# A change to a kernel

A Trainium2 kernel in raw Bass. Each change is traced through the code before it is run; then its result is given, and at the end why.

## The inputs

From the reference program:

~~~python
D_MODEL = 1024
BATCH = 1
SEQ = 256
DEPTH = 2
GRID_W = 64
CTX_LEN = 256
HEAD_DIM = 64
MIX_WIDTH = 1024
N_MOD = 9
FFN_HIDDEN = 2816
NORM_EPS = 1e-6
FOURIER_GROUPS = 4
FOURIER_WIDTH = FOURIER_GROUPS * HEAD_DIM
GLA_HEADS = 6
GLA_DK = 64
GLA_DV = 128
GLA_GATE_RANK = 16
GLA_TAU = 16.0
GLA_CHUNK = 64
CONV_GROUPS = 4
CONV_WIDTH = CONV_GROUPS * HEAD_DIM
CONV_TAPS = 3
DIFF_HEADS = 6
DIFF_DV = 2 * HEAD_DIM
Q_BLOCK = 128
ROPE_THETA = 10000.0
ROPE_AXIS_DIM = HEAD_DIM // 2
N_EVEN = (DEPTH + 1) // 2
N_ODD = DEPTH // 2
EVEN_SPLITS = (FOURIER_WIDTH, GLA_HEADS * GLA_DK, GLA_HEADS * GLA_DK, GLA_HEADS * GLA_DV, GLA_HEADS * GLA_DV, GLA_GATE_RANK, GLA_GATE_RANK)
EVEN_IN = sum(EVEN_SPLITS)
ODD_SPLITS = (CONV_WIDTH, CONV_WIDTH, CONV_WIDTH, DIFF_HEADS * 2 * HEAD_DIM, DIFF_HEADS * 2 * HEAD_DIM, DIFF_HEADS * DIFF_DV)
ODD_IN = sum(ODD_SPLITS)
N_MIXERS = 2
RET_QK_DIM = 256
RET_HEADS = D_MODEL // RET_QK_DIM
RET_V_DIM = 2 * RET_QK_DIM
RET_CHUNK = 128
def setup_inputs(seed=0):
    out = dict(first_inputs(seed))
    for name, value in second_inputs(seed + 1).items():
        if name != "x":
            out[name + "_2"] = value
    return out
def setup_inputs(seed=0):
    import zlib
    import numpy as np
    out = dict(_drawn_inputs(seed))
    spreads = {}
    factors = {'ada_b': 2.928,
     'norm_ffn1': 4.454,
     'norm_ffn2': 4.954,
     'gla_gate_b': 6.765,
     'gla_norm': 5.666,
     'conv_b': 187.438,
     'lambda_q1': 8.0,
     'lambda_k1': 8.0,
     'lambda_q2': 3.47,
     'diff_norm': 25.463,
     'rel_bias_2': 5.267}
    for name, (base, spread) in spreads.items():
        noise = np.random.default_rng([zlib.crc32(name.encode()), seed]).standard_normal(out[name].shape)
        drawn = base * np.exp(spread * noise) if base else spread * noise
        out[name] = jnp.asarray(drawn.astype(out[name].dtype))
    for name, factor in factors.items():
        out[name] = (out[name] * factor).astype(out[name].dtype)
    return out
~~~

## The kernel

This version passes the check below. Parts that the changes do not touch are left out, as marked.

~~~python
import math
from contextlib import ExitStack
import numpy as np
import concourse.bass as bass
from concourse import mybir
P = 128
F32 = mybir.dt.float32
F32R = mybir.dt.float32r
ALU = mybir.AluOpType
ACT = mybir.ActivationFunctionType
AX = mybir.AxisListType.X
D = 1024
KC = D // P
T = 256
TB = T // P
# ... lines 16 to 19 left out
EPS_LN = 1e-5
# ... lines 21 to 42 left out
XN, MID, TEMPS, WORK = 0, 32768, 90496, 106880
# ... lines 44 to 47 left out
        self.name, self.sem, self.step, self.value, self.at = name, sem, step, 0, {}
# ... lines 49 to 51 left out
    def then_inc(self, signal, *events):
        signal.value += signal.step
        for event in events:
            assert self.ins is None or signal.at[event] == signal.value, (signal.name, event)
            assert self.ins is not None or event not in signal.at, (signal.name, event)
            signal.at[event] = signal.value
        if self.ins is not None:
            self.ins.then_inc(signal.sem, signal.step)
# ... lines 60 to 65 left out
    def wait_ge(self, signal, event):
        if self.eng is None:
            return
        n = signal.at[event]
        if n > self.waited.get(signal.name, 0):
            self.eng.wait_ge(signal.sem, n)
            self.waited[signal.name] = n
    def matmul(self, out, lhsT, rhs, start, stop, loose=False):
        return Issued(self.eng and self.eng.matmul(out, lhsT, rhs, start=start, stop=stop, skip_group_check=loose))
    def transpose(self, out, in_):
        return Issued(self.eng and self.eng.transpose(out, in_, self.k.ident[:, :]))
    def activation(self, out, in_, func, scale=1.0, bias=0.0, accum=None):
        if accum is None:
            return Issued(self.eng and self.eng.activation(out, in_, func, bias=bias, scale=scale))
        return Issued(self.eng and self.eng.activation(out, in_, func, bias=bias, scale=scale, accum_out=accum))
    def tensor_tensor(self, out, a, b, op):
        return Issued(self.eng and self.eng.tensor_tensor(out, a, b, op))
# ... lines 83 to 86 left out
    def scalar_tensor_tensor(self, out, a, s, b, op0, op1):
        return Issued(self.eng and self.eng.scalar_tensor_tensor(out, a, s, b, op0, op1))
# ... lines 89 to 100 left out
    def bank(self, name, signal, event, hold=False, of=None):
        if of is not None:
            b = of[self.turns.get(of, 0) % len(of)]
            self.turns[of] = self.turns.get(of, 0) + 1
        else:
            while self.turn in self.holds:
                self.turn = (self.turn + 1) % 8
            b = self.turn
            self.turn = (b + 1) % 8
        if hold:
            self.holds.add(b)
        if b in self.used:
            self.wait_ge(*self.used[b])
        self.used[b] = (signal, event)
        self.k.bank_at[name] = b
        return self.k.psum[b]
# ... lines 117 to 128 left out
        at = (layer * MODS + part) * KC
        return self.mod_t[:, at:at + KC, :]
    def place(self, name, at, shape, dtype=F32):
        key = (name, at)
        if key not in self.placed:
            self.placed[key] = self.nc.alloc_sbuf_tensor_at(name, shape, dtype, offset=self.work + at)
        return self.placed[key]
    def out_of(self, name):
        return self.psum[self.bank_at[name]]
# ... lines 138 to 141 left out
def take(e, name, w, k0, kn, c0, cn, split=True, book=False):
# ... lines 143 to 146 left out
        u.name, u.index, u.kn, u.cn, u.split = name, len(k.stream), kn, cn, split
        u.src = w[k0 * P:(k0 + kn) * P, c0:c0 + cn].rearrange("(k p) c -> p k c", p=P)
# ... lines 149 to 187 left out
def dve_split(e, name, ahead=2):
    k = e.k
    end = min(k.units[name].turn + ahead + 1, len(k.split))
    while e.splits < end:
        u = k.split[e.splits]
        e.wait_ge(k.w_hi, u.index)
        e.tensor_tensor(u.lo_flat, u.raw_flat, u.hi_flat.bitcast(F32), ALU.subtract).then_inc(k.w_lo, u.index)
        e.splits += 1
# ... lines 196 to 202 left out
def project(e, u, c, x, n, bank, ks=range(KC), k0=0, start=True, stop=True):
    for kk in ks:
        wait_operand(e, x, kk)
        last = product3(e, bank[:, 0:n], u.hi[:, kk - k0, c:c + P], u.lo[:, kk - k0, c:c + P], x.hi[:, kk, 0:n],
                        x.lo[:, kk, 0:n], start and kk == ks[0], stop and kk == ks[-1])
    return last
def project_first(e, us, x, n, names, taken, aside={}, order=range(KC)):
# ... lines 210 to 219 left out
    for kk in order[1:]:
        if kk in aside:
            aside[kk](e)
        wait_operand(e, x, kk)
        for i in range(4):
            u, c = us[i // 2], (i % 2) * P
            last = product3(e, banks[i][:, 0:n], u.hi[:, kk, c:c + P], u.lo[:, kk, c:c + P], x.hi[:, kk, 0:n],
# ... lines 227 to 230 left out
def project_rows(e, u, x, tb, bank):
    for kk in range(KC):
        wait_operand(e, x, kk)
        last = product3(e, bank[:, 0:256], x.hi[:, kk, tb * P:(tb + 1) * P], x.lo[:, kk, tb * P:(tb + 1) * P],
# ... lines 235 to 238 left out
        bank = e.bank(names[q], *taken[q])
        project(e, u, q * P, x, n, bank).then_inc(e.k.product, names[q])
    u.last = names[1]
# ... lines 242 to 249 left out
    layer, at = divmod(i, MODS * 4)
    u = take(e, ("ada", i), k.io["ada_w"][layer], 0, KC, at * 256, 256, split=False)
    e.wait_ge(k.scalar, "cs")
    bank = e.bank(("ada", part), k.scalar, ("ada", part), hold=True) if c == 0 else k.out_of(("ada", part))
    for kk in range(KC):
        g = kk % 4
        mm = e.matmul(bank[32 * g:32 * g + 32, 0:256], k.cs[:, kk, 6 - 2 * c:38 - 2 * c], u.raw[:, kk, :], c == 0 and kk < 4,
                      c == 3 and kk >= 4, loose=True)
        if kk >= 4:
            mm.then_inc(k.product, ("ada", i, kk))
    u.last = ("ada", i, KC - 1)
# ... lines 261 to 269 left out
    bank = e.bank(("fold", part), k.vector, ("mod", part))
# ... lines 271 to 273 left out
        mm = e.matmul(bank[:, 8 * j:8 * j + 8], k.ada_rows[:, part % 2, j * P:(j + 1) * P], k.fold[:, :], True, True)
# ... lines 275 to 300 left out
    at = part * KC
# ... lines 302 to 343 left out
    for kk in range(1, KC - 1):
# ... lines 345 to 354 left out
def act_std(e, name, ncol, width, eps, stat, done):
    k = e.k
    e.wait_ge(k.product, done)
    e.activation(k.rs[:, 0:ncol], stat[:, 0:ncol], ACT.Sqrt, scale=1.0 / width,
                 bias=k.eps[:, 0:1] if eps == EPS_RMS else k.eps[:, 1:2]).then_inc(k.scalar, ("std", name))
def dve_diags(e, name, ncol):
    k = e.k
    e.wait_ge(k.scalar, ("std", name))
    e.reciprocal(k.rs2[:, 0:ncol], k.rs[:, 0:ncol]).then_inc(k.vector, ("rstd", name))
# ... lines 364 to 370 left out
def pe_keep_busy(e, n):
    k = e.k
    bank = e.bank("spare", None, None)
    del e.used[k.bank_at["spare"]]
    for _ in range(n):
        e.matmul(bank[:, 0:P], k.ident[:, :], k.ones[:, :], True, True)
def pe_rms_rows(e, nid, n, taken):
    k = e.k
    stat = e.bank(("stat", nid), k.scalar, ("std", nid))
    if e.ada_next >= ADA_STEPS:
        pe_keep_busy(e, 5)
    e.wait_ge(k.pooled, ("sum", nid, KC - 2))
    for tb in range(n // P):
        e.matmul(stat[:, tb:tb + 1], k.acc[:, tb * P:(tb + 1) * P], k.ones[:, 0:1], tb == 0, False, loose=True)
    e.wait_ge(k.scalar, ("square", nid, KC - 1))
    for tb in range(n // P):
        mm = e.matmul(stat[:, tb:tb + 1], k.sq[:, (KC - 1) % 2, tb * P:(tb + 1) * P], k.ones[:, 0:1], False, True, loose=True)
    mm.then_inc(k.product, ("stat", nid))
# ... lines 389 to 397 left out
def act_prenorm(e, nid, n, layer, part, first):
# ... lines 399 to 403 left out
    last = n // T - 1
    for kk in range(KC):
        for c in range(n // T):
            cs = slice(c * T, (c + 1) * T)
            e.wait_ge(k.vector, ("scaled", nid, kk, c))
            ins = e.activation(k.x.hi[:, kk, cs], k.tmp[:, kk % 2, cs], ACT.Identity, bias=k.mod(layer, part)[:, kk, c:c + 1])
            done = [("part", nid, kk, c)] + [(("x", nid), "hi", kk)] * (c == last)
            ins.then_inc(k.scalar, *done)
        if kk == 1:
            act_split(e, first, ahead=1)
def dve_prenorm(e, nid, n, layer, part, gain, first):
# ... lines 415 to 420 left out
    e.scalar_tensor_tensor(k.coef[:, :, :], k.mod(layer, part + 1), 1.0, g, ALU.add, ALU.mult).then_inc(
# ... lines 422 to 425 left out
    def scaled(kk):
# ... lines 427 to 429 left out
        for c in range(n // T):
            cs = slice(c * T, (c + 1) * T)
            done = [("scaled", nid, kk, c)] + [("scaled", nid, kk)] * (c == n // T - 1)
            e.scalar_tensor_tensor(k.tmp[:, kk % 2, cs], k.hT[:, kk, cs], k.coef[:, kk, c:c + 1], rows[:, cs],
                                   ALU.mult, ALU.mult).then_inc(k.vector, *done)
    scaled(0)
    for kk in range(KC):
# ... lines 437 to 448 left out
def dve_gate(e, stage, layer, part, factor):
# ... lines 450 to 452 left out
    e.tensor_scalar(k.gate[:, :, :], k.mod(layer, part), factor, ALU.mult).then_inc(k.vector, ("gate", stage))
def dve_gated(e, stage, half, kk, name, done, n):
    k = e.k
    bank = k.out_of(name)
    e.wait_ge(k.product, done)
    e.wait_ge(k.vector, ("gate", stage))
# ... lines 459 to 462 left out
    ins.then_inc(k.vector, ("h", stage, half, kk))
NORMED_BY = {"c0": 0, "att_out": 1, "c1": 2}
def dve_residual(e, stage, half, kk, name, done, first):
    k = e.k
    bank = k.out_of(name)
    e.wait_ge(k.product, done)
    if half == first:
        if stage in NORMED_BY:
            e.wait_ge(k.pooled, ("normed", NORMED_BY[stage], kk))
        ins = e.scalar_tensor_tensor(k.hT[:, kk, 0:T], k.hT[:, kk, 0:T], ALPHA, bank[:, 0:T], ALU.mult, ALU.add)
    else:
        e.wait_ge(k.vector, ("h", stage, half - 1, kk))
        ins = e.tensor_tensor(k.hT[:, kk, 0:T], k.hT[:, kk, 0:T], bank[:, 0:T], ALU.add)
# ... lines 476 to 483 stand in the diff
                k.pooled, ("total", which, kk))
        else:
            e.tensor_copy(k.acc[:, 0:T], k.hT[:, 0, 0:T]).then_inc(k.pooled, ("total", which, 0))
# ... lines 487 to 490 left out
def out_name(f, half, m):
    return (f, "out", half, m)
def pe_ffn(e, f, w_in, w_out, x, n, between, gate):
    k, e.ada_owed = e.k, True
    for half, (j0, jn) in enumerate(HALVES):
        for j in range(j0, j0 + jn, 2):
            names = [in_name(f, j, base, q) for base in range(2) for q in range(2)]
            taken = [(k.scalar, (f, "silu", j, q)) for q in range(2)] + [(k.vector, (f, "gated", j, q)) for q in range(2)]
# ... lines 499 to 503 left out
            else:
                for base in range(2):
                    u = take(e, (f, "in", j, base), w_in, 0, KC, base * FFN + j * P, 256)
                    pe_pair(e, u, x, n, names[2 * base:2 * base + 2], taken[2 * base:2 * base + 2])
            between(e)
# ... lines 509 to 511 left out
        for c in range(KC // 2):
            names = [out_name(f, half, 2 * c + q) for q in range(2)]
            banks = [e.bank(names[q], k.vector, ("h", f, half, 2 * c + q)) for q in range(2)]
            for part in range(2):
                u = take(e, (f, "out", half, c, part), w_out, j0 + part * hk, hk, c * 256, 256)
                for q in range(2):
                    project(e, u, q * P, hid, n, banks[q], range(part * hk, part * hk + hk), part * hk, part == 0,
# ... lines 519 to 524 stand in the diff
        e.wait_ge(k.product, in_name(f, j, 0, q))
        if j:
            e.wait_ge(k.vector, (f, "gated", j - 2, q))
        e.activation(k.sg[:, q, 0:n], k.out_of(in_name(f, j, 0, q))[:, 0:n], ACT.Silu).then_inc(k.scalar, (f, "silu", j, q))
    def hid_hi(half, j0, j, q):
        hid = hidden(k, (f, half))
        e.wait_ge(k.vector, (f, "gated", j, q))
        if half:
            e.wait_ge(k.product, (out_name(f, 0, KC - 1), 1))
        e.activation(hid.hi[:, j - j0 + q, 0:n], k.tmp[:, q, 0:n], ACT.Copy).then_inc(k.scalar, (hid.tag, "hi", j - j0 + q))
    for half, (j0, jn) in enumerate(HALVES):
        for j in range(j0, j0 + jn, 2):
# ... lines 537 to 544 left out
                act_split(e, (f, "in", j, 1))
                hid_hi(half, j0, j, 0)
                hid_hi(half, j0, j, 1)
            between(e)
# ... lines 549 to 555 stand in the diff
            between(e)
def dve_ffn(e, f, n, between, gate, update):
    k, e.ada_owed = e.k, True
    def gated(half, j0, j, q):
# ... lines 560 to 562 left out
        if j == 0 and f in NORMED_BY:
            e.wait_ge(k.pooled, ("normed", NORMED_BY[f], KC - 1))
# ... lines 565 to 567 left out
        e.tensor_tensor(k.tmp[:, q, 0:n], k.out_of(in_name(f, j, 1, q))[:, 0:n], k.sg[:, q, 0:n], ALU.mult).then_inc(
            k.vector, (f, "gated", j, q))
        e.wait_ge(k.scalar, (hid.tag, "hi", j - j0 + q))
        e.tensor_tensor(hid.lo[:, j - j0 + q, 0:n], k.tmp[:, q, 0:n], hid.hi[:, j - j0 + q, 0:n].bitcast(F32),
                        ALU.subtract).then_inc(k.vector, (hid.tag, "lo", j - j0 + q))
    for half, (j0, jn) in enumerate(HALVES):
        for j in range(j0, j0 + jn, 2):
            dve_split(e, (f, "in", j, 0))
            if j:
                dve_split(e, (f, "in", j, 1))
            gated(half, j0, j, 0)
            gated(half, j0, j, 1)
            between(e)
# ... lines 581 to 586 stand in the diff
            update(e, half, 2 * c + 1, out_name(f, half, 2 * c + 1), (out_name(f, half, 2 * c + 1), 1))
            between(e)
def pe_tiles(e, s, w, cols, x, n, taken, between, aside={}, order=range(KC)):
    names = [(s, c, q) for c in cols for q in range(2)]
    us = [take(e, (s, c), w, 0, KC, c, 256) for c in cols[0:2]]
    project_first(e, us, x, n, names[0:4], [taken(i) for i in range(4)], aside, order)
    between(e)
    for a, c in enumerate(cols[2:], 2):
        u = take(e, (s, c), w, 0, KC, c, 256)
        pe_pair(e, u, x, n, names[2 * a:2 * a + 2], [taken(2 * a), taken(2 * a + 1)])
        between(e)
def over_tiles(e, s, cols, split, out, between):
# ... lines 599 to 607 left out
MIX_COLS = [0, 256, 512, 768]
def pe_mix_out(e, s, w, x, n, between, aside={}):
    e.ada_owed = True
    pe_tiles(e, s, w, MIX_COLS, x, n, lambda i: (e.k.vector, ("h", s, 1, i)), between, aside)
def act_mix_out(e, s, between, after):
    e.ada_owed = True
    over_tiles(e, s, MIX_COLS, act_split, lambda i, name: after(e, 1, i), between)
def dve_mix_out(e, s, between, update):
    e.ada_owed = True
    over_tiles(e, s, MIX_COLS, dve_split, lambda i, name: update(e, 1, i, name, name), between)
def pe_deep_out(e, s, w, x, n):
    k = e.k
    for c in range(KC // 2):
        names = [(s, 256 * c, q) for q in range(2)]
        banks = [e.bank(names[q], k.vector, ("h", s, 1, 2 * c + q)) for q in range(2)]
        for k0 in (0, KC):
            u = take(e, (s, c, k0), w, k0, KC, c * 256, 256)
            for q in range(2):
# ... lines 626 to 675 stand in the diff
        if split:
            e.activation(k.x2.hi[:, kk, 0:T], k.tmp[:, kk % 2, 0:T], ACT.Identity, bias=bias).then_inc(
                k.scalar, (("ln", which), "hi", kk))
        else:
            e.activation(k.hT[:, kk, 0:T], k.tmp[:, kk % 2, 0:T], ACT.Identity, bias=bias).then_inc(
                k.scalar, ("normed", which, kk))
# ... lines 682 to 697 stand in the diff
                e.wait_ge(k.vector, (("ln", which), "lo", kk - 2))
            else:
                e.wait_ge(k.scalar, ("normed", which, kk - 2))
        e.scalar_tensor_tensor(k.tmp[:, kk % 2, 0:T], k.hT[:, kk, 0:T], gain, rows[:, 0:T], ALU.mult, ALU.mult).then_inc(
            k.vector, ("scaled", "ln", which, kk))
        if split:
# ... lines 704 to 715 stand in the diff
    return ap.rearrange("p (a b) -> p a b", b=1)
class Even:
    def __init__(self, k):
# ... lines 719 to 731 left out
        two, last = k.place("gla_att", XN, [P, 2, 2, n]), k.place("gla_st2", XN + 8192, [P, 2, 7, P])
# ... lines 733 to 746 left out
        at = 64 * (par ^ hl)
# ... lines 748 to 750 left out
EVEN_OUT, EVEN_HEADS = (0, 1, 2, 3), (4, 5, 6, 7)
FOURIER = [(c, s) for c in range(2) for s in range(2)]
def sp_even_early(e):
    k = e.k
    t = Even(k)
    e.wait_ge(k.pooled, "gw_zeros")
# ... lines 757 to 773 left out
    bank = e.bank("even_g", k.scalar, "zg")
    project(e, u, 0, x, n, bank).then_inc(k.product, "even_g")
    u.last = "even_g"
    for i, c0 in enumerate(EVEN_ROWS):
        u = take(e, ("even", c0), w, 0, KC, c0, 256)
        for tb in range(4):
            bank = e.bank(("even", c0, tb), k.vector, ("rows", c0, tb))
            project_rows(e, u, x, tb, bank).then_inc(k.product, ("even", c0, tb))
        u.last = ("even", c0, 3)
# ... lines 783 to 803 left out
        bank = e.bank(("gates", m, d), k.vector, ("biased", m, d))
# ... lines 805 to 808 left out
    bank = e.bank(("four_d", c), k.scalar, ("four_y", c))
# ... lines 810 to 813 left out
        for tb in range(2):
# ... lines 815 to 822 left out
def pe_pair_inside(e, t, m):
    k = e.k
    for d in range(2):
        bank = e.bank(("keys", m, d), k.scalar, ("ksn", m, d))
        e.wait_ge(k.vector, ("ks", m, d))
        for tb in range(4):
            mm = e.transpose(bank[:, tb * P:(tb + 1) * P], t.ks[:, m, d, tb * P:(tb + 1) * P])
        mm.then_inc(k.product, ("keys", m, d))
    for d in range(2):
        e.wait_ge(k.pooled, ("kd", m, d))
        e.wait_ge(k.vector, ("qd", m, d))
        banks = [e.bank(("inside", m, d, hl), k.vector, ("min", m, d, hl)) for hl in range(2)]
        for tb in range(4):
# ... lines 836 to 857 left out
        for tb in range(4):
# ... lines 859 to 879 left out
        bank = e.bank(("gla_turn", hd), k.vector, ("gla_y", hd), of=EVEN_HEADS)
        e.wait_ge(k.vector, ("normed", "gla", hd))
        for tb in range(4):
            mm = e.transpose(bank[:, tb * P:(tb + 1) * P], t.turned(hd)[:, tb * P:(tb + 1) * P])
        mm.then_inc(k.product, ("gla_turn", hd))
def pe_even_out(e):
# ... lines 886 to 888 left out
    taken = lambda i: (k.vector, ("h", s, 1, i), False, EVEN_OUT if i < 4 else None)
# ... lines 890 to 979 left out
        for tb in range(4):
# ... lines 981 to 998 left out
        at = c0 - 1024
        for tb in range(4):
# ... lines 1001 to 1150 left out
    bank = e.bank(("rope", tag, i), k.vector, ("rope_sin", tag, i))
# ... lines 1152 to 1183 left out
        self.sq = k.place("df_sq", MID + 48192, [P, P])
# ... lines 1185 to 1192 left out
ODD_OUT, ODD_CHUNKS = (4, 5, 6, 7), (2, 3, 4, 5, 6, 7, 0, 1)
# ... lines 1194 to 1221 left out
        bank = e.bank((s, col, j), k.scalar, ("raw", "odd", i))
        project(e, u, j * P, x, n, bank).then_inc(k.product, (s, col, j))
        u.last = (s, col, j)
# ... lines 1225 to 1228 left out
        c, tb = divmod(b, 4)
# ... lines 1230 to 1232 left out
        bank = e.bank(("odd_v", c, tb), k.vector, ("odd_v", c, tb), of=ODD_V)
# ... lines 1234 to 1257 left out
def pe_odd_out(e):
    k, s = e.k, ("mix", 1)
    e.ada_owed = True
    taken = lambda i: (k.vector, ("h", s, 1, i), False, ODD_OUT if i < 4 else None)
# ... lines 1262 to 1273 left out
    bank = e.bank(("diff_turn", i), k.scalar, ("aT", i), of=ODD_TURN)
    e.wait_ge(k.vector, ("diff_a", i))
    for kb in range(4):
        mm = e.transpose(bank[:, kb * P:(kb + 1) * P], t.e[:, i % t.NS, 0, kb * P:(kb + 1) * P])
# ... lines 1278 to 1281 left out
    g, at = divmod(i, 4)
    bank = e.bank(("diff_o", g), k.vector, ("diff_normed", 4 * g + 3), of=ODD_SUM) if at == 0 else k.out_of(("diff_o", g))
# ... lines 1284 to 1286 left out
        mm = e.matmul(bank[:, at * P:(at + 1) * P], t.aT[:, i % t.NS, kb, :], t.v[:, kb, hd * P:(hd + 1) * P], kb == 0, kb == 3)
# ... lines 1288 to 1290 left out
    bank = e.bank(("diff_f", g), k.vector, (("mix", 1), "lo", 3 + 2 * g), of=ODD_SCORES)
    for i in range(4 * g, 4 * g + 4):
        e.wait_ge(k.vector, ("diff_normed", i))
        mm = e.transpose(bank[:, (i % 4) * P:(i % 4 + 1) * P], t.o[:, i, :])
# ... lines 1295 to 1309 left out
        bank = k.out_of((*name, j))
# ... lines 1311 to 1377 left out
def dve_odd(e):
# ... lines 1379 to 1397 left out
    def spread(g):
# ... lines 1399 to 1404 left out
    def normed(g):
        js = slice(4 * g, 4 * g + 4)
        e.wait_ge(k.scalar, ("diff_std", g))
        e.reciprocal(t.norm[:, 2, js], t.norm[:, 1, js]).then_inc(k.vector, ("diff_rstd", g))
        e.wait_ge(k.vector, ("diff_rstd", g))
        e.tensor_tensor(t.norm[:, 2, js], t.norm[:, 2, js], t.sc[:, js, 6], ALU.mult).then_inc(k.vector, ("diff_scale", g))
        e.wait_ge(k.vector, ("diff_scale", g))
        for i in range(4 * g, 4 * g + 4):
            e.tensor_scalar(t.o[:, i, :], k.out_of(("diff_o", g))[:, (i % 4) * P:(i % 4 + 1) * P], t.norm[:, 2, i:i + 1],
                            ALU.mult).then_inc(k.vector, ("diff_normed", i))
# ... lines 1415 to 1422 left out
        c, tb = divmod(b, 4)
# ... lines 1424 to 1498 left out
class Retention:
# ... lines 1500 to 1510 left out
        self.S = k.place("rt_S", XN + 16384, [P, RET_HEADS, 384])
        self.y = k.place("rt_y", XN + 22528, [P, 2, TB, RET_DV])
        self.sq = k.place("rt_sq", XN + 30720, [P, RET_DV])
        self.out = Operand("ret", k.place("rt_hi", MID, [P, 16, T], F32R), k.place("rt_lo", MID + 32768, [P, 16, T], F32R))
        self.dst = [(self.q if m < 8 else self.k)[:, m % 8, :] for m in range(16)]
    def sums(self, hd, tb=None):
        return self.sc[:, hd, 0, :] if tb is None else self.sc[:, hd, 0, tb:tb + 1]
    def neg_mean(self, hd, tb=None):
        return self.sc[:, hd, 1, :] if tb is None else self.sc[:, hd, 1, tb:tb + 1]
    def spread(self, hd, tb=None):
        return self.sc[:, hd, 2, :] if tb is None else self.sc[:, hd, 2, tb:tb + 1]
    def rstd(self, hd, tb=None):
# ... lines 1523 to 1549 left out
        for tb in range(TB):
            bank = e.bank(("ret_v", c, tb), k.vector, ("ret_v", c, tb))
            project_rows(e, u, x, tb, bank).then_inc(k.product, ("ret_v", c, tb))
        u.last = ("ret_v", c, 1)
# ... lines 1554 to 1567 left out
    bank = e.bank(("ret_s", hd), k.vector, ("ret_S", hd))
    e.wait_ge(k.vector, ("turned", "ret", 15))
    for jb, (i0, i1, at) in enumerate(((0, T, 0), (P, T, T))):
# ... lines 1571 to 1579 left out
    bank = e.bank(("ret_o", hd, 0), k.scalar, ("ret_y", hd, 0))
    e.matmul(bank[:, :], t.S[:, hd, 0:P], t.v[:, 0, vs], True, True).then_inc(k.product, ("ret_o", hd, 0))
    bank = e.bank(("ret_o", hd, 1), k.scalar, ("ret_y", hd, 1))
# ... lines 1583 to 1587 left out
        bank = e.bank(("ret_t", hd, i), k.vector, ("ret_gated", hd, i))
# ... lines 1589 to 1604 left out
        for tb in range(TB):
# ... lines 1606 to 1612 left out
        for tb in range(TB):
# ... lines 1614 to 1618 left out
        e.activation(t.rstd(hd), t.spread(hd), ACT.Sqrt, scale=1.0 / RET_DV, bias=k.eps[:, 1:2]).then_inc(
            k.scalar, ("ret_std", hd))
# ... lines 1621 to 1662 left out
        for tb in range(TB):
# ... lines 1664 to 1689 left out
        for tb in range(TB):
# ... lines 1691 to 1732 left out
        at = (2 if r == 0 else 0) + h
        return self.sc[:, p, at:at + 1]
    def den(self, p, r, h=None):
        at = 6 if r == 0 else 4
        return self.sc[:, p, at:at + 2] if h is None else self.sc[:, p, at + h:at + h + 1]
    def inv(self, p, r, h=None):
        at = 10 if r == 0 else 8
# ... lines 1740 to 1747 left out
    at = 3 * (s // 2) + 2 * (s % 2)
    return ATT_V[at:at + 2 - s % 2] if s < Dilated.PAIRS else []
def sp_bias_tables(e):
    k = e.k
    t = Dilated(k)
    e.wait_ge(k.product, (out_name("c0", 1, KC - 1), 1))
# ... lines 1754 to 1761 left out
def sp_bias_windows(p):
    def issue(e):
# ... lines 1764 to 1766 left out
        e.wait_ge(k.pooled, ("normed", 1, KC - 1))
# ... lines 1768 to 1772 left out
def pe_dilated(e, x):
# ... lines 1774 to 1790 left out
    def values_unit(u):
        j, g = u
        unit = take(e, ("att_v", j, g), w, 0, KC, 6144 + 1024 * g + 256 * j, 256)
        bank = e.bank(("att_v", j, g), k.vector, ("att_v", j, g), of=ATT_SUM)
        for tb in range(TB):
            last = project_rows(e, unit, x, tb, bank[:, 256 * tb:256 * tb + 256])
        last.then_inc(k.product, ("att_v", j, g))
        unit.last = ("att_v", j, g)
    for s in range(t.PAIRS):
# ... lines 1800 to 1808 left out
        if s:
            pe_att_turn1(e, t, s - 1, 2)
        if len(units) > 1:
# ... lines 1812 to 1817 stand in the diff
    def last_but_one(e):
        pe_att_values(e, t, t.PAIRS - 2)
        for r in range(3):
# ... lines 1821 to 1827 stand in the diff
    banks = [[e.bank(("att_s", p, h, i), k.vector, ("att_sum", p, h, i), of=ATT_SCORES) for h in range(2)] for i in range(2)]
    e.wait_ge(k.scalar, ("att", 1, 23))
    for g in range(3):
# ... lines 1831 to 1845 left out
def pe_att_turn1(e, t, p, r):
    k = e.k
    bank = e.bank(("att_t", p, r), k.scalar, ("pT", p, r), of=ATT_TURN)
    for i in range(2):
        h, g = divmod(2 * r + i, 3)
        e.wait_ge(k.pooled, ("att_p", p, 1, h))
# ... lines 1852 to 1854 left out
def pe_att_turn0(e, t, p):
    k = e.k
    for h in range(2):
        bank = e.bank(("att_t", p, 3 + h), k.scalar, ("pT", p, 3 + h), of=ATT_TURN)
        e.wait_ge(k.pooled, ("att_p", p, 0, h))
# ... lines 1860 to 1864 left out
    bank = e.bank(("att_o", p), k.vector, ("att", "lo", p), of=ATT_SUM)
# ... lines 1866 to 1876 left out
def act_dilated(e):
    k = e.k
    t = Dilated(k)
    def out(part):
        def copy(i, name):
# ... lines 1882 to 1884 left out
            e.activation((t.k if part else t.q)[:, i, :], k.out_of(name)[:, 0:T], ACT.Copy).then_inc(
# ... lines 1886 to 1892 left out
    def turned(p, r):
        bank = k.out_of(("att_t", p, r))
# ... lines 1895 to 1897 left out
        if r < 3:
            e.activation(t.pT[:, 2 * r:2 * r + 2, 1:3, :], bank[:, :].rearrange("p (a b c) -> p a b c", a=2, b=2),
                         ACT.Copy).then_inc(k.scalar, ("pT", p, r))
        else:
            at = 3 * (r - 3)
            e.activation(t.pT[:, at:at + 3, 0, :], bank[:, 0:3 * P].rearrange("p (a b) -> p a b", a=3), ACT.Copy).then_inc(
# ... lines 1904 to 1906 left out
    for s in range(t.PAIRS + 2):
# ... lines 1908 to 1914 left out
        if s >= 2:
# ... lines 1916 to 1918 left out
            e.activation(t.out.hi[:, s - 2, :], k.out_of(("att_o", s - 2))[:, 0:T], ACT.Copy).then_inc(
# ... lines 1920 to 1930 left out
def dve_dilated(e):
# ... lines 1932 to 1935 left out
    for g in range(3):
        e.wait_ge(k.product, ("bias_rows", g))
        e.tensor_tensor(t.wide[:, g, :], k.out_of(("bias_rows", g))[0:16, 0:384], t.mk[:, g, :], ALU.add).then_inc(
# ... lines 1939 to 2014 left out
def pe_start(e, x):
# ... lines 2016 to 2022 left out
    stat = e.bank(("stat", 0), k.scalar, ("std", 0))
    e.wait_ge(k.vector, ("first_sum", KC - 1))
    for tb in range(n // P):
        mm = e.matmul(stat[:, tb:tb + 1], k.acc[:, tb * P:(tb + 1) * P], k.ones[:, 0:1], True, True)
# ... lines 2027 to 2030 left out
        bank = e.bank(("start", c), k.scalar, ("start", c))
        e.wait_ge(k.scalar, "cs")
        for at, i in enumerate((4 + c, c)):
# ... lines 2034 to 2042 left out
        bank = e.bank(("start_fold", c), k.vector, ("first_mod", c))
# ... lines 2044 to 2049 left out
    taken = [(k.scalar, ("a0", "silu", 0, q)) for q in range(2)] + [(k.vector, ("a0", "gated", 0, q)) for q in range(2)]
    def products(kk, tiles):
        wait_operand(e, x, kk)
        for i in tiles:
            u, c = us[i // 2], (i % 2) * P
            last = product3(e, banks[i][:, 0:n], u.hi[:, kk, c:c + P], u.lo[:, kk, c:c + P], x.hi[:, kk, 0:n],
# ... lines 2056 to 2075 left out
def act_start(e):
    k, n = e.k, 2 * T
    for kk in range(KC):
# ... lines 2079 to 2086 left out
    for c in range(4):
# ... lines 2088 to 2090 left out
        e.activation(k.ada_rows[:, c % 2, :], k.out_of(("start", c))[:, 0:256], ACT.Copy).then_inc(k.scalar, ("start", c))
        e.wait_ge(k.vector, ("first_mod", c))
        for kk in range(2 * c, 2 * c + 2):
            e.wait_ge(k.vector, ("scaled", 0, kk))
# ... lines 2095 to 2099 left out
def dve_start(e):
    k, n = e.k, 2 * T
    for kk in range(1, KC):
# ... lines 2103 to 2105 left out
        e.tensor_tensor(k.acc[:, 0:n], k.acc[:, 0:n], k.sq[:, kk % 2, 0:n], ALU.add).then_inc(k.vector, ("first_sum", kk))
    dve_diags(e, 0, n // P)
    dve_split(e, START[0], ahead=0)
    dve_split(e, START[1], ahead=0)
# ... lines 2110 to 2117 left out
    for c in range(4):
# ... lines 2119 to 2121 left out
        for part in (1, 0):
            bias = k.small("ada_b", part * KC + 2 * c, part * KC + 2 * c + 2).rearrange("p (k o) -> p k o", o=1)
            e.tensor_tensor(k.mod(0, part)[:, chunks, :], sums[:, :, 1 - part, :], bias.broadcast_to([P, 2, 2]), ALU.add).then_inc(
# ... lines 2125 to 2127 left out
        e.scalar_tensor_tensor(k.coef[:, chunks, :], k.mod(0, 1)[:, chunks, :], 1.0, gain, ALU.add, ALU.mult).then_inc(
# ... lines 2129 to 2132 left out
        for kk in range(2 * c, 2 * c + 2):
# ... lines 2134 to 2140 left out
            ins.then_inc(k.vector, ("scaled", 0, kk))
            low(kk)
    e.ada_next = 8
def pe_program(e):
    k, io = e.k, e.k.io
    e.wait_ge(k.load("ident"), "ident")
    e.wait_ge(k.load("small"), "small")
    e.wait_ge(k.pooled, "one")
# ... lines 2149 to 2174 left out
def act_program(e):
    k = e.k
    e.wait_ge(k.load("small"), "small")
    e.wait_ge(k.pooled, "cs_zeros")
    e.activation(k.cs[:, :, 6:8], k.small("cond").rearrange("p (k c) -> p k c", c=2), ACT.Silu).then_inc(k.scalar, "cs")
    for l, n2 in ((0, 2 * T), (1, T)):
# ... lines 2181 to 2194 left out
        act_mix_out(e, ("mix", l), act_ada_step, after(("mix", l), nid + 2, n2, 1))
        act_prenorm(e, nid + 2, n2, l, 6, (f"b{l}", "in", 0, 0))
        act_ffn(e, f"b{l}", n2, act_ada_step, lambda e: act_ada_until(e, l, 8), after(f"b{l}", nid + 3, n2, 1))
    act_std(e, 6, TB, D, EPS_RMS, k.out_of(("stat", 6)), ("stat", 6))
    for kk in range(KC):
        e.wait_ge(k.vector, ("final_norm", kk))
        e.activation(k.x2.hi[:, kk, :], k.hT[:, kk, 0:T], ACT.Copy).then_inc(k.scalar, (("x", 6), "hi", kk))
    act_retention(e)
    act_deep_out(e, "ret_out")
# ... lines 2204 to 2210 stand in the diff
def dve_program(e):
    k = e.k
    e.wait_ge(k.load("small"), "small")
    e.wait_ge(k.load("ident"), "ident")
    for l, n2 in ((0, 2 * T), (1, T)):
        def gated(stage, n):
            return lambda e, half, kk, name, done: dve_gated(e, stage, half, kk, name, done, n)
# ... lines 2218 to 2228 left out
    dve_diags(e, 6, TB)
    e.wait_ge(k.product, ("row", e.diags - 1))
    for kk in range(KC):
        e.scalar_tensor_tensor(k.hT[:, kk, 0:T], k.hT[:, kk, 0:T], k.small("final_norm", kk, kk + 1),
                               k.out_of(("rows", 6))[:, 0:T], ALU.mult, ALU.mult).then_inc(k.vector, ("final_norm", kk))
        e.wait_ge(k.scalar, (("x", 6), "hi", kk))
        e.tensor_tensor(k.x2.lo[:, kk, :], k.hT[:, kk, 0:T], k.x2.hi[:, kk, :].bitcast(F32), ALU.subtract).then_inc(
            k.vector, (("x", 6), "lo", kk))
    def residual(stage, first):
# ... lines 2238 to 2247 stand in the diff
def pool_program(e):
    k = e.k
    e.memset(k.cs[:, :, :], 0.0).then_inc(k.pooled, "cs_zeros")
    e.memset(k.ones[:, :], 1.0)
    e.memset(k.eps[:, 0:1], EPS_RMS)
    e.memset(k.eps[:, 1:2], EPS_LN)
    e.memset(k.one[:, :], 1.0).then_inc(k.pooled, "one")
# ... lines 2255 to 2264 left out
    e.memset(k.mean, 1.0 / D).then_inc(k.pooled, "mean")
    pool_sum(e, "ret_out", 0)
    for which, stage in ((0, "c0"), (1, "att_out"), (2, "c1")):
        pool_layer_norm(e, which)
# ... lines 2269 to 2274 stand in the diff
    for i in range(4):
        e.dma_start(k.hT[:, 2 * i:2 * i + 2, :], io["hT"][:, 2 * i:2 * i + 2, :]).then_inc(k.load(f"hT{i}"), "hT")
    e.dma_start(k.ident[:, :], io["ident"]).then_inc(k.load("ident"), "ident")
    e.dma_start(k.fold[:, :], io["fold"]).then_inc(k.load("fold"), "fold")
    for i in range(len(k.stream) + 16):
        for at, others in k.others:
# ... lines 2281 to 2284 left out
    for kk in range(0, KC, 2):
        e.wait_ge(k.scalar, ("normed", 3, kk + 1))
        e.dma_start(io["out"][:, kk:kk + 2, :], k.hT[:, kk:kk + 2, 0:T]).then_inc(k.load("out"), ("out", kk))
    e.wait_ge(k.load("out"), ("out", KC - 2))
def build(nc, io):
    with ExitStack() as ctx:
# ... lines 2291 to 2295 left out
        k.nc, k.io, k.new_sem = nc, io, sem
        k.hT, k.small_t, k.ident = sb("hT", [P, KC, 2 * T]), sb("small", [P, SMALL_N]), sb("ident", [P, P])
        k.ones, k.eps, k.one = sb("ones", [P, P]), sb("eps", [P, 2]), sb("one", [P, 1])
        k.cs, k.fold, k.mod_t = sb("cs", [P, KC, 38]), sb("fold", [P, 8]), sb("mod", [P, 2 * MODS * KC, 2])
        k.mean = k.cs[:, :, :].rearrange("p k c -> p (k c)")[:, 0:P]
        k.coef, k.gate, k.rs, k.rs2 = sb("coef", [P, KC, 2]), sb("gate", [P, KC, 2]), sb("rs", [P, 24]), sb("rs2", [P, 24])
# ... lines 2302 to 2305 left out
        assert k.work + WORK <= nc.sbuf_top
        k.placed = {}
        k.psum = [ctx.enter_context(nc.psum_tensor(f"bank{i}", [P, 512], F32)) for i in range(8)]
# ... lines 2309 to 2315 stand in the diff
        k.product = Signal("product", sem("s_product"))
        k.scalar, k.w_hi = Signal("scalar", sem("s_scalar")), Signal("w_hi", sem("s_w_hi"))
        k.vector, k.w_lo = Signal("vector", sem("s_vector")), Signal("w_lo", sem("s_w_lo"))
        k.pooled = Signal("pooled", sem("s_pooled"))
# ... lines 2320 to 2322 left out
        k.stream, k.split, k.units, k.others = [], [], {}, []
# ... lines 2324 to 2454 left out
~~~

## The check

Each version is built for the chip and then run in the instruction-level simulator with its race detector on. The run must end, and the outputs must be finite and agree with the reference within bounds. A version can fail by a data race, a semaphore race, a deadlock, NaN or inf, wrong values, a read of memory that it has not written, or a refusal by the build. The simulator fills memory that was never written with NaN and refuses most reads of bytes that still belong to an earlier tile. The race detector takes semaphore waits and drains, with what follows from them, as order. Queue order serves between TensorE's matmuls and transposes, except in the row-tile case below; on another engine it does not order a compute instruction's write after an earlier compute instruction's read, whatever the distance. It also counts as data races, when nothing orders them, two engines on one PSUM bank and 32-partition quadrant, reads included; two matmuls from different row tiles of one tiling mode into one bank and quadrant; and two Pool instructions in which different Q7 cores both read or both write the same 16 partitions, the cores being counted from each operand's start partition. A wait on an engine's compute instruction covers its earlier compute instructions. Most reads of SBUF or PSUM bytes last written under another tensor's name are refused, padding included.

## Change 1, to the kernel above

~~~diff
--- before.py
+++ after.py
@@ -476,8 +476,10 @@
     ins.then_inc(k.vector, ("h", stage, half, kk))
 def pool_sum(e, stage, which):
     k = e.k
-    for kk in range(KC - 1):
+    for kk in range(KC - 2):
         e.wait_ge(k.vector, ("h", stage, 1, kk))
+        if kk == SHIFT_CHUNKS:
+            e.wait_ge(k.product, ("shift", which))
         if kk:
             e.wait_ge(k.pooled, ("total", which, kk - 1))
             e.tensor_tensor(k.acc[:, 0:T], k.acc[:, 0:T], k.hT[:, kk, 0:T], ALU.add).then_inc(
@@ -519,6 +521,8 @@
                             part == 1).then_inc(k.product, (names[q], part))
                 u.last = (names[1], part)
             between(e)
+            if half and c == 2 and f in LN_STAGES:
+                pe_ln_shift(e, f)
 def act_ffn(e, f, n, between, gate, after):
     k, e.ada_owed = e.k, True
     def silu(j, q):
@@ -549,7 +553,12 @@
         if half == 0:
             gate(e)
         for c in range(KC // 2):
+            norm_next = half and c == 3 and f in LN_STAGES
+            if norm_next:
+                act_ln_shift(e, f)
             act_split(e, (f, "out", half, c, 0))
+            if norm_next:
+                act_ln_squares(e, f)
             act_split(e, (f, "out", half, c, 1))
             after(e, half, 2 * c)
             after(e, half, 2 * c + 1)
@@ -581,6 +590,15 @@
         if half == 0:
             gate(e)
         for c in range(KC // 2):
+            if half and c == 3 and f in LN_STAGES:
+                dve_ln_shifted(e, f)
+                dve_split(e, (f, "out", half, c, 0))
+                dve_ln_six(e, f)
+                for kk in (KC - 2, KC - 1):
+                    update(e, half, kk, out_name(f, half, kk), (out_name(f, half, kk), 1))
+                    dve_ln_last(e, f, kk)
+                dve_split(e, (f, "out", half, c, 1))
+                continue
             dve_split(e, (f, "out", half, c, 0))
             dve_split(e, (f, "out", half, c, 1))
             update(e, half, 2 * c, out_name(f, half, 2 * c), (out_name(f, half, 2 * c), 1))
@@ -626,50 +644,111 @@
                 project(e, u, q * P, x, n, banks[q], range(k0, k0 + KC), k0, k0 == 0, k0 == KC).then_inc(
                     k.product, (names[q], k0))
             u.last = (names[1], k0)
+        if c == 2:
+            pe_ln_shift(e, s)
 def act_deep_out(e, s):
     for c in range(KC // 2):
+        if c == 3:
+            act_ln_shift(e, s)
         act_split(e, (s, c, 0))
+        if c == 3:
+            act_ln_squares(e, s)
         act_split(e, (s, c, KC))
 def dve_deep_out(e, s, update):
     for c in range(KC // 2):
+        if c == 3:
+            dve_ln_shifted(e, s)
         dve_split(e, (s, c, 0))
+        if c == 3:
+            dve_ln_six(e, s)
         dve_split(e, (s, c, KC))
         for q in range(2):
             update(e, 1, 2 * c + q, (s, 256 * c, q), ((s, 256 * c, q), KC))
+            if c == 3:
+                dve_ln_last(e, s, 2 * c + q)
 LN_STAGES = ("ret_out", "c0", "att_out", "c1")
+SHIFT_CHUNKS = 4
+def ln_shifted(k, kk):
+    return k.tmp[:, 1, kk % 2 * T:kk % 2 * T + T]
+def pe_ln_shift(e, stage):
+    k, which = e.k, LN_STAGES.index(stage)
+    bank = e.bank(("shift", which), k.scalar, ("shift", which))
+    e.wait_ge(k.pooled, ("total", which, SHIFT_CHUNKS - 1))
+    e.wait_ge(k.pooled, "mean")
+    e.matmul(bank[:, 0:T], k.mean, k.acc[:, 0:T], True, True).then_inc(k.product, ("shift", which))
+def act_ln_shift(e, stage):
+    k, which = e.k, LN_STAGES.index(stage)
+    e.wait_ge(k.product, ("shift", which))
+    e.activation(k.ln_shift, k.out_of(("shift", which))[:, 0:T], ACT.Copy, scale=KC / SHIFT_CHUNKS).then_inc(
+        k.scalar, ("shift", which))
+def act_ln_squares(e, stage):
+    k, which = e.k, LN_STAGES.index(stage)
+    for kk in range(0, KC - 2, 2):
+        e.wait_ge(k.vector, ("shifted", which, kk + 1))
+        out = k.sq[:, kk // 2, :] if kk < 4 else k.tmp[:, 0, :]
+        e.activation(out, k.tmp[:, kk // 2 % 2, :], ACT.Square).then_inc(k.scalar, ("spread", which, kk + 1))
+def dve_ln_shifted(e, stage):
+    k, which = e.k, LN_STAGES.index(stage)
+    e.wait_ge(k.scalar, ("shift", which))
+    shift = k.ln_shift.rearrange("p (o n) -> p o n", o=1).broadcast_to([P, 2, T])
+    for kk in range(0, KC - 2, 2):
+        if kk == 4:
+            e.wait_ge(k.scalar, ("spread", which, 1))
+        e.wait_ge(k.vector, ("h", stage, 1, kk + 1))
+        e.tensor_tensor(k.tmp[:, kk // 2 % 2, :].rearrange("p (k n) -> p k n", k=2), k.hT[:, kk:kk + 2, 0:T], shift,
+                        ALU.subtract).then_inc(k.vector, ("shifted", which, kk + 1))
+def dve_ln_six(e, stage):
+    k, which = e.k, LN_STAGES.index(stage)
+    for i, more in enumerate((k.sq[:, 1, :], k.tmp[:, 0, :])):
+        e.wait_ge(k.scalar, ("spread", which, 2 * i + 3))
+        if i:
+            e.wait_ge(k.vector, ("four", which))
+        e.tensor_tensor(k.sq[:, 0, :], k.sq[:, 0, :], more, ALU.add).then_inc(k.vector, ("six" if i else "four", which))
+def dve_ln_last(e, stage, kk):
+    k, which = e.k, LN_STAGES.index(stage)
+    if kk == KC - 2:
+        e.wait_ge(k.scalar, ("spread", which, 3))
+    e.wait_ge(k.vector, ("h", stage, 1, kk))
+    e.tensor_tensor(ln_shifted(k, kk), k.hT[:, kk, 0:T], k.ln_shift, ALU.subtract).then_inc(
+        k.vector, ("shifted", which, kk))
 def pe_layer_norm(e, which):
-    k = e.k
-    bank = e.bank(("mean", which), k.vector, ("centred", which, KC - 2))
+    k, stage = e.k, LN_STAGES[which]
+    mean = e.bank(("mean", which), k.vector, ("scaled", "ln", which, 0))
     stat = e.bank(("ln_stat", which), k.scalar, ("std", ("ln", which)))
     rows = e.bank(("ln_rows", which), k.vector, ("scaled", "ln", which, KC - 1), hold=True)
-    e.wait_ge(k.pooled, ("total", which, KC - 2))
-    e.wait_ge(k.pooled, "mean")
-    e.matmul(bank[:, 0:T], k.mean, k.acc[:, 0:T], True, False)
-    e.wait_ge(k.vector, ("h", LN_STAGES[which], 1, KC - 1))
-    e.matmul(bank[:, 0:T], k.mean, k.hT[:, KC - 1, 0:T], False, True).then_inc(k.product, ("mean", which))
-    pe_keep_busy(e, 6)
-    for kk in range(0, KC, 2):
+    def column(src, first=False, last=False):
+        for tb in range(TB):
+            mm = e.matmul(stat[:, tb:tb + 1], src[:, tb * P:(tb + 1) * P], k.ones[:, 0:1], first and tb == 0, last, loose=True)
+        return mm
+    e.wait_ge(k.vector, ("six", which))
+    column(k.sq[:, 0, 0:T], first=True)
+    column(k.sq[:, 0, T:2 * T])
+    e.wait_ge(k.pooled, ("total", which, KC - 3))
+    e.matmul(mean[:, 0:T], k.mean, k.acc[:, 0:T], True, False)
+    for kk in (KC - 2, KC - 1):
+        e.wait_ge(k.vector, ("h", stage, 1, kk))
+        mm = e.matmul(mean[:, 0:T], k.mean, k.hT[:, kk, 0:T], False, kk == KC - 1)
+    mm.then_inc(k.product, ("mean", which))
+    for kk in (KC - 2, KC - 1):
         e.wait_ge(k.scalar, ("spread", which, kk))
-        for j in range(2):
-            for tb in range(TB):
-                at = j * T + tb * P
-                mm = e.matmul(stat[:, tb:tb + 1], k.sq[:, kk // 2 % 2, at:at + P], k.ones[:, 0:1], kk + j + tb == 0, kk + j == KC - 1,
-                              loose=True)
-        mm.then_inc(k.product, ("var", which, kk))
-    pe_keep_busy(e, 6)
+        column(ln_shifted(k, kk))
+    e.wait_ge(k.vector, ("off2", which))
+    column(k.ln_off, last=True).then_inc(k.product, ("var", which))
+    pe_keep_busy(e, 4)
     pe_rows(e, TB, [rows[:, tb * P:(tb + 1) * P] for tb in range(TB)])
     if which < 3:
         pe_keep_busy(e, 6)
     e.release(("ln_rows", which))
 def act_layer_norm(e, which, split=True):
     k = e.k
-    for kk in range(0, KC, 2):
-        e.wait_ge(k.vector, ("centred", which, kk))
-        if kk >= 4:
-            e.wait_ge(k.product, ("var", which, kk - 4))
-        e.activation(k.sq[:, kk // 2 % 2, :].rearrange("p (k n) -> p k n", k=2), k.hT[:, kk:kk + 2, 0:T],
-                     ACT.Square).then_inc(k.scalar, ("spread", which, kk))
-    act_std(e, ("ln", which), TB, D, EPS_LN, k.out_of(("ln_stat", which)), ("var", which, KC - 2))
+    for kk in (KC - 2, KC - 1):
+        e.wait_ge(k.vector, ("shifted", which, kk))
+        e.activation(ln_shifted(k, kk), ln_shifted(k, kk), ACT.Square).then_inc(k.scalar, ("spread", which, kk))
+        if kk == KC - 2:
+            e.activation(k.rs[:, 0:1], k.eps[:, 0:1], ACT.Sqrt)
+    e.wait_ge(k.product, ("mean", which))
+    e.activation(k.ln_mean, k.out_of(("mean", which))[:, 0:T], ACT.Copy).then_inc(k.scalar, ("mean", which))
+    act_std(e, ("ln", which), TB, D, EPS_LN, k.out_of(("ln_stat", which)), ("var", which))
     for kk in range(KC):
         bias = k.small("ln_bias", which * KC + kk, which * KC + kk + 1)
         e.wait_ge(k.vector, ("scaled", "ln", which, kk))
@@ -682,16 +761,16 @@
 def dve_layer_norm(e, which, split=True):
     k = e.k
     e.wait_ge(k.product, ("mean", which))
-    mean = k.out_of(("mean", which))[:, 0:T].rearrange("p (o n) -> p o n", o=1).broadcast_to([P, 2, T])
-    for kk in range(0, KC, 2):
-        e.tensor_tensor(k.hT[:, kk:kk + 2, 0:T], k.hT[:, kk:kk + 2, 0:T], mean, ALU.subtract).then_inc(
-            k.vector, ("centred", which, kk))
+    e.tensor_tensor(k.ln_shift, k.out_of(("mean", which))[:, 0:T], k.ln_shift, ALU.subtract).then_inc(k.vector, ("off", which))
+    e.wait_ge(k.vector, ("off", which))
+    e.scalar_tensor_tensor(k.ln_off, k.ln_shift, -D / P, k.ln_shift, ALU.mult, ALU.mult).then_inc(k.vector, ("off2", which))
     dve_diags(e, ("ln", which), TB)
     e.wait_ge(k.product, ("row", e.diags - 1))
     rows = k.out_of(("ln_rows", which))
     for kk in range(KC):
         gain = k.small("ln_gain", which * KC + kk, which * KC + kk + 1)
         bias = k.small("ln_bias", which * KC + kk, which * KC + kk + 1)
+        e.wait_ge(k.pooled, ("centred", which, kk))
         if kk >= 2:
             if split:
                 e.wait_ge(k.pooled, ("normed", which, kk - 2))
@@ -704,12 +783,22 @@
             e.wait_ge(k.scalar, (("ln", which), "hi", kk))
             e.scalar_tensor_tensor(k.x2.lo[:, kk, 0:T], k.tmp[:, kk % 2, 0:T], bias, k.x2.hi[:, kk, 0:T].bitcast(F32),
                                    ALU.add, ALU.subtract).then_inc(k.vector, (("ln", which), "lo", kk))
-def pool_layer_norm(e, which):
-    k = e.k
-    for kk in range(KC):
+def pool_layer_norm(e, which, split=True):
+    k = e.k
+    def normed(kk):
         e.wait_ge(k.vector, ("scaled", "ln", which, kk))
         e.tensor_scalar(k.hT[:, kk, 0:T], k.tmp[:, kk % 2, 0:T], k.small("ln_bias", which * KC + kk, which * KC + kk + 1),
                         ALU.add).then_inc(k.pooled, ("normed", which, kk))
+    e.wait_ge(k.scalar, ("mean", which))
+    e.wait_ge(k.vector, ("shifted", which, KC - 1))
+    for kk in range(KC):
+        if split and kk >= 3:
+            normed(kk - 3)
+        e.tensor_tensor(k.hT[:, kk, 0:T], k.hT[:, kk, 0:T], k.ln_mean, ALU.subtract).then_inc(
+            k.pooled, ("centred", which, kk))
+    if split:
+        for kk in range(KC - 3, KC):
+            normed(kk)
 def by_chunk(ap):
     return ap.rearrange("p (c i) -> p c i", i=GLA_CHUNK)
 def columns(ap):
@@ -1812,6 +1901,13 @@
             values_unit(units[1])
         if s:
             pe_att_turn0(e, t, s - 1)
+def after_third(act):
+    calls = []
+    def between(e):
+        calls.append(1)
+        if len(calls) == 2:
+            act(e, "att_out")
+    return between
 def pe_att_out(e):
     k = e.k
     t = Dilated(k)
@@ -1821,7 +1917,7 @@
             pe_att_turn1(e, t, t.PAIRS - 1, r)
         pe_att_turn0(e, t, t.PAIRS - 1)
     taken = lambda i: (k.vector, ("h", "att_out", 1, i), False, ATT_SCORES if i < 4 else None)
-    pe_tiles(e, "att_out", k.io["attn_w_out"], MIX_COLS, t.out, T, taken, lambda e: None,
+    pe_tiles(e, "att_out", k.io["attn_w_out"], MIX_COLS, t.out, T, taken, after_third(pe_ln_shift),
              {5: last_but_one, 6: lambda e: pe_att_values(e, t, t.PAIRS - 1)})
 def pe_att_scores1(e, t, p):
     k = e.k
@@ -2204,7 +2300,8 @@
     for l in range(2):
         if l:
             act_dilated(e)
-            act_mix_out(e, "att_out", lambda e: None, lambda e, half, kk: None)
+            act_mix_out(e, "att_out", after_third(act_ln_shift), lambda e, half, kk: None)
+            act_ln_squares(e, "att_out")
         act_layer_norm(e, 2 * l)
         act_ffn(e, f"c{l}", T, lambda e: None, lambda e: None, lambda e, half, kk: None)
         act_layer_norm(e, 2 * l + 1, split=l == 0)
@@ -2238,10 +2335,16 @@
         return lambda e, half, kk, name, done: dve_residual(e, stage, half, kk, name, done, first)
     dve_retention(e)
     dve_deep_out(e, "ret_out", residual("ret_out", 1))
+    def att_residual(e, half, kk, name, done):
+        residual("att_out", 1)(e, half, kk, name, done)
+        if kk == KC - 2:
+            dve_ln_six(e, "att_out")
+        if kk >= KC - 2:
+            dve_ln_last(e, "att_out", kk)
     for l in range(2):
         if l:
             dve_dilated(e)
-            dve_mix_out(e, "att_out", lambda e: None, residual("att_out", 1))
+            dve_mix_out(e, "att_out", after_third(dve_ln_shifted), att_residual)
         dve_layer_norm(e, 2 * l)
         dve_ffn(e, f"c{l}", T, lambda e: None, lambda e: None, residual(f"c{l}", 0))
         dve_layer_norm(e, 2 * l + 1, split=l == 0)
@@ -2269,6 +2372,7 @@
         if which == 1:
             pool_dilated(e)
         pool_sum(e, stage, which + 1)
+    pool_layer_norm(e, 3, split=False)
 def sp_program(e):
     k, io = e.k, e.k.io
     e.dma_start(k.small_t[:, :], io["small"]).then_inc(k.load("small"), "small")
@@ -2309,7 +2413,9 @@
         k.acc = k.place("acc", TEMPS, [P, 2 * T])
         k.sq = k.place("sq", TEMPS + 2048, [P, 2, 2 * T])
         k.tmp = k.place("tmp", TEMPS + 6144, [P, 2, 2 * T])
-        k.sg = k.sq2 = k.place("sg", TEMPS + 10240, [P, 2, 2 * T])
+        k.sg = k.place("sg", TEMPS + 10240, [P, 2, 2 * T])
+        k.ln_shift, k.ln_mean = (k.sg[:, 0, i * T:i * T + T] for i in range(2))
+        k.ln_off = k.sg[:, 1, 0:T]
         k.ada_rows = k.place("ada_rows", TEMPS + 14336, [P, 2, 256])
         k.x2 = Operand(None, k.place("x2_hi", XN, [P, KC, T], F32R), k.place("x2_lo", XN + 8192, [P, KC, T], F32R))
         k.x = Operand(None, k.place("x_hi", XN, [P, KC, 2 * T], F32R), k.place("x_lo", XN + 16384, [P, KC, 2 * T], F32R))
~~~

### Trace

1. Hunks in order, without judgement.
 - `pool_sum` stops at chunk 5 and waits `("shift", which)` at chunk 4; touches `k.acc`.
 - `pe_ffn`, `act_ffn`, `dve_ffn` and the deep-out functions call new shift, square and "six" helpers around c = 2 and 3.
 - New helpers use `k.tmp`, `k.sq`, `k.ln_shift` and a PSUM bank `("shift", which)`.
 - `pe_layer_norm`, `act_layer_norm`, `dve_layer_norm` and `pool_layer_norm` are rewritten: bank `mean`, bank `ln_stat`, `k.ln_mean`, `k.ln_off`, and centring moved to Pool.
 - `after_third`, `att_residual` and the three programs wire the att_out stage; Pool gains `pool_layer_norm(e, 3, split=False)`.
 - `build` drops the alias `k.sq2` and names slices of `sg`: `ln_shift` = [0, 0:256], `ln_mean` = [0, 256:512], `ln_off` = [1, 0:256]. No space grows.

2. Does the partial sum race or block? Pool makes totals 0, 1, 2, 3; PE waits `("total", which, 3)` and multiplies `k.mean` by `k.acc`. At kk = 4 Pool waits `("shift", which)` before adding, so acc is not overwritten under the matmul. PE issues the shift after its c = 2 products, which need no later Pool total, so there is no cycle. The last total is 5 = KC - 3, which `pe_layer_norm` waits for. Scale `KC / SHIFT_CHUNKS` = 2 turns a sum of four chunks over 1024 into a mean of four. Closed.

3. Are the sg slices free? In the c stages silu writes `sg[:, q, 0:256]`, read by DVE's gated multiply. ACT's write of `ln_shift` waits the shift product, PE waited total 3, and Pool waited h 3, which DVE increments after every gated multiply. The next silu after a norm follows ACT's wait on `("var", which)`, which covers PE's read of `ln_off`. Closed. Other users of `sq2`, if any, are in lines left out.

4. Pairs in `dve_ln_shifted`: kk = 0 writes tmp[0], kk = 2 writes tmp[1], kk = 4 writes tmp[0] again after `("spread", which, 1)`, so ACT has finished reading it. ACT squares pair 0 to sq[0], pair 1 to sq[1], pair 2 in place in tmp[0]. `dve_ln_six` waits spreads 3 and 5, and waits `four` before rewriting sq[0]. `dve_ln_last` at kk = 6 waits spread 3 before writing tmp[1, 0:256]; kk = 7 uses the other half. These close.

5. Can DVE's reordered splits in `dve_ffn` block? Updates 6 and 7 need products of part 1, whose split now textually follows them. `end = min(turn + ahead + 1, ...)` with ahead = 2 makes the call for part 0 cover turn, turn + 1 and turn + 2, so part 1 is already split. The ACT side is `act_split`, whose body is left out; its part-0 call precedes the squares, as DVE's does. No printed line shows a cycle.

6. Now `dve_layer_norm`. Its first instruction follows `e.wait_ge(k.product, ("mean", which))` and is `e.tensor_tensor(k.ln_shift, k.out_of(("mean", which))[:, 0:T], k.ln_shift, ALU.subtract)`: DVE reads the mean bank, all four quadrants. `act_layer_norm` also does `e.wait_ge(k.product, ("mean", which))` and then `e.activation(k.ln_mean, k.out_of(("mean", which))[:, 0:T], ACT.Copy)`: ACT reads the same bank and quadrants. Is either read ordered with the other?
 - DVE's waits before `off`: product mean, and, apart from its splits' waits on `w_hi`, nothing from ACT later than spread 5.
 - ACT's waits before its copy: shifted 6, shifted 7 and product mean. Shifted 7 comes before `off` on DVE; `off` itself is not waited for.
 - The increments `("mean", which)` on scalar and `("off", which)` on vector are waited for by Pool and DVE, not by each other's partner before the reads.
 So one PE increment releases both reads and nothing separates them. The Trainium skill's PSUM page counts ScalarE-read with VectorE-read on one bank and quadrant as a collision that can return wrong data. The check counts it as a data race, reads included.

7. Was this pair present before? The removed code read the mean bank from DVE alone, and ACT squared `hT` from SBUF. The ACT copy is a new access, needed because Pool has no PSUM access and must read `k.ln_mean`. It runs in all four norms, starting with ret_out's.

8. A second question: `off` writes `k.ln_shift` in place while `dve_ln_last(7)` reads it. DVE's wait between them is product mean. PE reached that matmul after `six`, total 5, h 6 and h 7; h 7 is incremented before shifted 7 is issued. The wait on shifted 7 exists in ACT and Pool, but not in a chain reaching `off`. Split instructions in between increment `w_lo`, which PE does not wait for before mean. Queue order on DVE does not order a write after an earlier read here, so this is another unordered pair on printed lines.

9. Remaining places. The dummy `Sqrt` to `k.rs[:, 0:1]` comes before `act_std`'s write on the same engine, and the two are ordered: ACT increments spread 7 after the dummy, PE waits for it before `var`, and `act_std` waits for `var`; its earlier DVE reader belongs to a past norm. Pool's centring waits scalar mean (PE's reads of hT chunks 6 and 7 are done) and shifted 7 (DVE's reads are done). Pool order is centred 0, 1, 2, normed 0, centred 3; scaled 2 needs centred 2 and normed 0, so the interleave does not lock. In `stat`, one start flag at the first column and then accumulation leaves the other column's bits clear on its first write, so it overwrites. Algebraically the sum of squared deviations minus 1024·off² is right: `-D / P` = -8 summed over 128 partitions gives -1024 times.

10. Weighing: values, liveness and operand legality look sound on the printed lines. Two unordered pairs remain, both met at the first layer norm: the `ln_shift` overwrite, and the ACT and DVE reads of the mean bank after one common increment. Both are missing orders in the program rather than chance timings, and both are data races. The forecast is that the race detector stops this version at the first norm.

Verdict before the run: it fails with a data race (chance of passing: 4 in 100).

### Result

The version failed with a data race.

~~~text
PsumBankConflict: PSUM bank conflict (core 0): Activation READ(bank6) and the earlier DVE READ(bank6) both use PSUM bank 6, partitions 0-31, and nothing orders them: the earlier instruction is DVE instruction #1190 and engine Activation is only synchronized with DVE instructions through #1189.
Prior Instruction I-24695 : DVE TensorTensor wait:S[s_product]>=940 out=[dt.float32@sg_52_set:[[1024, 128], [1, 256]]] in=[dt.float32@bank6_set:[[512, 128], [1, 256]], dt.float32@sg_52_set:[[1024, 128], [1, 256]]] op=AluOpType.subtract  update:S[s_vector]++1
Current Instruction I-21480 : ACT Activation wait:S[s_product]>=940 out=[dt.float32@sg_52_set+256:[[1024, 128], [1, 256]]] in=[dt.float32@bank6_set:[[512, 128], [1, 256]], 0, 1, 0] func=ActivationFunctionType.Copy  update:S[s_scalar]++1
~~~

## Trying a fix

Step 6 found it: ACT I-21480 and DVE I-24695 (#1190) both wait only `s_product` >= 940 and read bank 6; ACT is synchronized only through #1189. A repair can order these reads; DVE waiting for ACT's scalar mean also closes step 8's `ln_shift` pair.

~~~diff
--- before.py
+++ after.py
@@ -761,5 +761,5 @@
 def dve_layer_norm(e, which, split=True):
     k = e.k
-    e.wait_ge(k.product, ("mean", which))
+    e.wait_ge(k.scalar, ("mean", which))
     e.tensor_tensor(k.ln_shift, k.out_of(("mean", which))[:, 0:T], k.ln_shift, ALU.subtract).then_inc(k.vector, ("off", which))
     e.wait_ge(k.vector, ("off", which))
~~~

ACT's copy follows product mean and shifted 7, so its scalar increment orders the matmuls, the ACT read and the last DVE read of `ln_shift` before `off`. The bank's release event then covers both readers. The copy needs nothing from `off`, so no cycle arises; counts and space are unchanged. The remaining risk is a second fault in the att_out or final norm, behind left-out lines, which the early stop hid. Chance of passing: 82 in 100.

The patched version passed the check.

The run confirms that the wait on ACT's scalar mean removes the reported conflict and that no other fault stops this version in the simulator; it was not run on a chip. The patch cures the fault by ordering the reads. In return, DVE's subtraction can no longer overlap ACT's copy or the ACT instructions before it, among them the squares of chunks 6 and 7. No further place is shown that needs mending.

## Why change 1 failed

The rule is that two engines may not access one PSUM bank and quadrant unordered, reads included. A common wait on the matmul orders each reader after PE, not one after the other. Before the change DVE was the only reader. On a chip an overlap would do harm: the Trainium skill's PSUM page measured ScalarE-read against VectorE-read raising `PSUM_COLLISION` on 20 of 20 executes, with mostly wrong data for colliding readers.

The trace in hindsight. The forecast was right, and step 6 decided it. Step 10's "both are data races" is borne out for one pair only: no run names step 8's pair, and the patched version orders it as well, so its run cannot say whether it was a fault of its own. Step 9's factor recounts: -8 times 128 gives -1024. Step 5, and step 6's "nothing from ACT later than spread 5", rest on the left-out body of `act_split`. The pass settles the doubts about locks and values for the simulator only.

To carry over. When a change gives a PSUM bank a second reading engine, check that, where the two use the same quadrant, one reader is ordered after the other, by a wait on its increment or through a chain of waits. A shared wait on the producing matmul releases both together, and reads against reads collide too.
